# A change to a kernel

A Trainium2 kernel in raw Bass. Each change is traced through the code before it is run; then its result is given, and at the end why.

## The inputs

From the reference program:

~~~python
D_MODEL = 2048
BATCH = 1
SEQ = 256
DEPTH = 1
HEAD_DIM = 128
DIL_GROUPS = ((128, 1), (512, 4), (2048, 16))
HEADS_PER_DIL_GROUP = 4
N_HEADS_A = HEADS_PER_DIL_GROUP * len(DIL_GROUPS)
N_HEADS_B = 4
WIDTH_A = N_HEADS_A * HEAD_DIM
WIDTH_B = N_HEADS_B * HEAD_DIM
A_OUT = HEADS_PER_DIL_GROUP * HEAD_DIM
D_IN = 3 * WIDTH_A + 3 * WIDTH_B + 2 * D_MODEL
D_FF = 5632
CONV_WIDTH = 3
PLE_DIM = 256
BLOCK = 128
RMS_EPS = 1e-6
ALIBI_MAX = 8.0
N_Q_HEADS = 16
N_KV_HEADS = 2
HEAD_DIM_2 = 64
Q_PER_KV = N_Q_HEADS // N_KV_HEADS
WINDOW = 128
ATTN_WIDTH = N_Q_HEADS * HEAD_DIM_2
KV_WIDTH = N_KV_HEADS * HEAD_DIM_2
SSM_GROUP = 16
SSM_GROUPS = 32
SSM_WIDTH = SSM_GROUP * SSM_GROUPS
SSM_STATE = 64
DT_MIN = 0.001
DT_MAX = 0.1
IN_COLS = ATTN_WIDTH + 2 * KV_WIDTH + SSM_WIDTH + 2 * D_MODEL
NEG_BIG = -1e30
_drawn_inputs = setup_inputs
def setup_inputs(seed=0):
    out = dict(first_inputs(seed))
    for name, value in second_inputs(seed + 1).items():
        if name != "x":
            out[name + "_2"] = value
    return out
def setup_inputs(seed=0):
    import zlib
    import numpy as np
    out = dict(_drawn_inputs(seed))
    spreads = {}
    factors = {'conv_b': 6.741,
     'attn_norm_g_2': 8.0,
     'b_in_2': 8.0,
     'attn_sinks_2': 8.0,
     'ssm_a_re_2': 64.0,
     'ssm_a_im_2': 64.0,
     'ssm_log_dt_2': 64.0,
     'ssm_b_re_2': 64.0,
     'ssm_b_im_2': 64.0,
     'ssm_c_re_2': 64.0,
     'ssm_c_im_2': 64.0,
     'b_glu_2': 8.0,
     'ffn_norm_g_2': 5.733,
     'conv_b_2': 8.0,
     'final_norm_g_2': 7.775}
    for name, (base, spread) in spreads.items():
        noise = np.random.default_rng([zlib.crc32(name.encode()), seed]).standard_normal(out[name].shape)
        drawn = base * np.exp(spread * noise) if base else spread * noise
        out[name] = __import__('jax').numpy.asarray(drawn.astype(out[name].dtype))
    for name, factor in factors.items():
        out[name] = (out[name] * factor).astype(out[name].dtype)
    return out
~~~

## The kernel

This version passes the check below. Parts that the changes do not touch are left out, as marked.

~~~python
import math
from contextlib import ExitStack
import numpy as np
import concourse.bass as bass
from concourse import mybir
F32 = mybir.dt.float32
F32R = mybir.dt.float32r
I32 = mybir.dt.int32
ALU = mybir.AluOpType
ACT = mybir.ActivationFunctionType
AX = mybir.AxisListType
P = 128
TOK = 256
D = 2048
DT = D // P
FF = 5632
FT = FF // P
EPS = 1e-6
NEG = -1e30
PIECE_KT = 4
GROUP = 256
RING = 4
# ... lines 23 to 46 left out
TAB = {"dist0": (0, BLK), "dist1": (BLK, BLK), "dist2": (2 * BLK, BLK), "penb": (3 * BLK, BLK),
       "distw": (4 * BLK, BLK),
       "tri": (5 * BLK, P), "ident": (5 * BLK + P, P), "ones": (5 * BLK + 2 * P, P)}
# ... lines 50 to 53 left out
for _name, _n in (("g_mix_pre", 16), ("g_mix_post", 16), ("g_ffn_pre", 16), ("g_ffn_post", 16),
                  ("attn_norm_g_2", 16), ("ffn_norm_g_2", 16), ("final_norm_g_2", 16),
                  ("conv_w", 3 * 88), ("conv_b", 88), ("conv_w_2", 3 * 44), ("conv_b_2", 44),
                  ("b_in_2", 46), ("b_glu_2", 8), ("ssm_d_2", 4), ("attn_sinks_2", 16),
                  ("ssm_a_re_2", 16), ("ssm_a_im_2", 16), ("ssm_log_dt_2", 16)):
    PAR[_name] = (_at, _n)
    _at += _n
PAR_COLS = _at
class Stage:
    def __init__(self, name, slots, bodies, x, x_ready, evac):
# ... lines 64 to 70 stand in the diff
        assert self.ppb % RING == 0
    def walk(self, first):
        crossed = self.crossed if first else ()
        return list(crossed) + [(s, j) for s, n in enumerate(self.pieces) for j in range(n) if (s, j) not in crossed]
    def through(self, i, s):
        if isinstance(i, int) and i == 0:
            return max(n for n, (at, _) in enumerate(self.walk(True)) if at == s) + 1
        return i * self.ppb + sum(self.pieces[:s + 1])
def place(stages):
    piece = group = 0
    done = {"act": 0, "dve": 0}
    owner, before, last = [], [], {}
    for st in stages:
        st.piece0, st.group0, st.evac0 = piece, group, done[st.evac]
        n = st.bodies * len(st.slots)
# ... lines 86 to 92 left out
        piece += st.bodies * st.ppb
        group += n
    for st in stages:
        st.owner, st.before = owner, before
    return piece, group
def build(nc, a, out):
    with ExitStack() as ctx:
        def sb(name, shape, dt=F32, scope=ctx):
            return scope.enter_context(nc.sbuf_tensor(name, shape, dt))
        def sem(name):
            return ctx.enter_context(nc.semaphore(name))
        hT = sb("hT", [P, DT, TOK])
# ... lines 105 to 116 left out
        w_hi = sb("w_hi", [P, RING, PIECE_KT, GROUP], F32R)
        sb("before_w_lo", [P, 32])
        w_lo = sb("w_lo", [P, RING, PIECE_KT, GROUP], F32R)
# ... lines 120 to 130 left out
        COLUMNS = (1, 6)
# ... lines 132 to 134 left out
        def param(name, j):
            return par[:, PAR[name][0] + j:PAR[name][0] + j + 1]
        def param_at(name, j):
            return par[:, bass.ds(PAR[name][0] + j, 1)]
        ident, ones, tri = table("ident"), table("ones"), table("tri")
# ... lines 140 to 153 left out
        mT, eT, tmp, sg, sq_x = over(
# ... lines 155 to 157 left out
        pooled = lambda n: n - (n > 2)
        sq_slot = lambda n, k: squares_of(n)[:, 2 * k:2 * k + 2, :]
        sq_sum = lambda n: squares_of(n)[:, 4:6, :]
# ... lines 161 to 178 left out
        bank = [ctx.enter_context(nc.psum_tensor(f"bank{i}", [P, 512], F32)) for i in range(2)]
        ps_a = [ctx.enter_context(nc.psum_tensor(f"ps_a{i}", [P, 512], F32)) for i in range(2)]
        ps_t = [ctx.enter_context(nc.psum_tensor(f"ps_t{i}", [P, 512], F32)) for i in range(2)]
        ps_o = ctx.enter_context(nc.psum_tensor("ps_o", [P, 512], F32))
        ps_n = ctx.enter_context(nc.psum_tensor("ps_n", [P, 512], F32))
# ... lines 184 to 188 left out
        hi_ready, lo_ready = sem("hi_ready"), sem("lo_ready")
        piece_used = sem("piece_used")
        evacuated = {"act": sem("evac_act"), "dve": sem("evac_dve")}
        x_hi_ready = sem("x_hi_ready")
        split_ready = sem("split_ready")
        f_ready = sem("f_ready")
        consts, halved = sem("consts"), sem("halved")
        gained = sem("gained")
        resid_ready = sem("resid_ready")
# ... lines 198 to 203 stand in the diff
        gated, gated_hi = sem("gated"), sem("gated_hi")
        biased_ready = sem("biased_ready")
        v_turned, v_kept = sem("v_turned"), sem("v_kept")
        sc_ready, sc_read, s_max = sem("sc_ready"), sem("sc_read"), sem("s_max")
        p_exp, recip_ready, p_norm = sem("p_exp"), sem("recip_ready"), sem("p_norm")
        p_turned, pt_kept = sem("p_turned"), sem("pt_kept")
# ... lines 210 to 226 left out
        stored, weighted = sem("stored"), sem("weighted")
        def cols(w, kt, x0, step, at=0):
# ... lines 229 to 233 left out
        SPLIT = {}
# ... lines 235 to 253 left out
        st_out = Stage("out", pair("w_out"), 4, act_x, main_x(SPLIT["merged"]), "act")
# ... lines 255 to 269 left out
        st_down2 = Stage("down2", quad("w_down_2", FT), 2, f_x, lambda j: (f_ready, 22 + 2 * j + 2), "dve")
        stages = [st_in, st_mix, st_rest, st_branch, st_out, st_up, st_down, st_ple, st_gate,
                  st_in2, st_in2b, st_glu, st_in2c, st_branch2, st_out2, st_up2, st_down2]
        for st in (st_up, st_gate, st_up2):
            st.crossed = CROSSED
        st_in.crossed, st_in.spare, st_in.written_out, st_in.hi_first = ACROSS, ps_a, 2, 0
        st_in.late = {11: [(0, 0)], 12: [(0, 1)], 15: [(1, 0)]}
# ... lines 277 to 292 stand in the diff
            if st.banks is not None:
                kind, n = st.banks[s % len(st.banks)]
                return (bank if kind == "bank" else ps_t)[n]
            return bank[(st.group0 + s) % 2]
        def with_epilogue(eng, st, piece, epilogue, beside=None, carried=None, carry_at=None, ahead=0, late=None):
            n = len(st.slots)
            def body(i, first):
                for at, (s, j) in enumerate(st.walk(first)):
                    if not (first and at < ahead):
                        piece(i, at, s)
                    if isinstance(i, int) and beside:
                        beside(i * st.ppb + at)
                    if first and carried:
                        at0 = min(3, st.pieces[0] - 1) if carry_at is None else carry_at
                        for n_carried, one_carried in enumerate(carried if isinstance(carried, tuple) else (carried,)):
                            if at == at0 + 3 * n_carried:
                                one_carried()
                    if isinstance(i, int) and (late or st.late):
                        for e in (late or st.late).get(i * st.ppb + at, ()) if epilogue else ():
                            epilogue(*e)
                    elif j == min(3, st.pieces[s] - 1) and epilogue and not (first and s < st.lag):
                        epilogue(i if s >= st.lag else i - 1, (s - st.lag) % n)
            bodies(eng, st, body)
            if epilogue and st.lag == 2:
                return (lambda: epilogue(st.bodies - 1, n - 2)), (lambda: epilogue(st.bodies - 1, n - 1))
            return (lambda: epilogue(st.bodies - 1, n - 1)) if epilogue else None
        def stack_u(eng, m):
            k, rows = m % STATE_RING, slice(32 * (m % STATE_BLOCK), 32 * (m % STATE_BLOCK) + 32)
            at = m // STATE_BLOCK % 2
            for j, half in enumerate((u_hi, u_lo, u_hi)):
                eng.dma_start(u_stack[32 * j:32 * j + 32, k, :].bitcast(F32), half[rows, at, :].bitcast(F32)).then_inc(u_landed[k], 16)
        block = ctx.enter_context(nc.Block())
        @block.sync
        def _(sp):
            sp.dma_start(par[:, 0:DT], a["params"][:, 0:DT]).then_inc(first_landed, 16)
            for st in stages:
# ... lines 329 to 359 left out
                def matrices(n):
                    for c in which(lambda c: at_chunk(c) - 3, 4, n):
                        sp.wait_ge(piece_used, st_down.piece0)
# ... lines 363 to 367 left out
                def body(i, first, st=st):
                    at_row = [col(i) if isinstance(i, int) else sp.snap(col(i)) for _, col, _, _ in st.slots]
                    for at, (s, j) in enumerate(st.walk(first)):
                        w, _, kt, _ = st.slots[s]
                        q = st.piece0 + i * st.ppb + at
                        k = at % RING
                        n = min(PIECE_KT, kt - j * PIECE_KT)
                        if not (first and st.piece0 + at < RING):
                            sp.wait_ge(lo_ready, q - RING + 1)
                            sp.sem_inc(slots_freed, 1)
                        c0 = j * PIECE_KT * GROUP
                        sp.dma_start(w_raw[:, k, 0:n, :].rearrange("p k n -> p (k n)"),
                                     w[bass.ds(at_row[s], P), c0:c0 + n * GROUP]).then_inc(raw_landed[k], 16)
                        if st is st_in2:
                            states(at)
                        if st is st_down:
                            matrices(i * st.ppb + at)
                        if st is st_in and first and 1 <= at < 4:
                            if at == 1:
                                sp.wait_ge(x_landed[0], 16)
                            sp.dma_start(hT[:, 4 * at:4 * at + 4, :], a["xT"][:, 4 * at:4 * at + 4, :]
                                         ).then_inc(x_landed[at], 16)
                        if st is st_in and first and at == 4:
                            sp.dma_start(ones, a["tables"][:, ONES_AT:]).then_inc(ones_landed, 16)
                        if st is st_in and isinstance(i, int) and i == 1 and at == 2:
                            sp.dma_start(par[:, DT:], a["params"][:, DT:]).then_inc(par_landed, 16)
                        if st is st_in and isinstance(i, int) and i == 1 and at == 5:
                            sp.dma_start(tab[:, 0:ONES_AT], a["tables"][:, 0:ONES_AT]).then_inc(tab_landed, 16)
                        if st is st_mix and at == 0:
                            sp.dma_start(pT[:, :, :], a["pT"]).then_inc(p_landed, 16)
                bodies(sp, st, body)
            for n, (t, k) in enumerate(STORES):
                if n % 2 == 0:
                    sp.wait_ge(split_ready, at + n + 1)
                    sp.dma_start(out[:, t:t + k, :], hT[:, t:t + k, :]).then_inc(stored, 16)
            sp.wait_ge(stored, 16 * len(STORES))
        @block.tensor
        def _(pe):
            def mm(o, l, r, start, stop):
                return pe.matmul(o, l, r, start=start, stop=stop, skip_group_check=True)
            def stream(st, beside=None, inside=None):
                xh, xl = st.x
                def body(i, first):
                    for at, (s, j) in enumerate(st.walk(first)):
                        _, _, kt, x0 = st.slots[s]
                        ps = bank_of(st, i, s)
                        if j == 0 and isinstance(i, int):
                            before = st.before[st.group0 + i * len(st.slots) + s]
                            if before is not None:
                                eng, n = st.owner[before]
                                pe.wait_ge(evacuated[eng], n)
                        elif j == 0:
                            behind = 2 if st.banks is None else len(st.banks)
                            pe.wait_ge(evacuated[st.evac], st.evac0 + i * len(st.slots) + s + 1 - behind)
                        q = st.piece0 + i * st.ppb + at
                        k = at % RING
                        n = min(PIECE_KT, kt - j * PIECE_KT)
                        if first and s == 0 and st.hi_first is not None:
                            pe.wait_ge(hi_ready, q + 1)
                            for t in range(n):
                                if t % 2 == 0:
                                    pe.wait_ge(x_hi_ready, st.hi_first + 2 * j + t // 2 + 1)
                                for c in range(2):
                                    mm(ps[:, c * TOK:(c + 1) * TOK], w_hi[:, k, t, c * P:(c + 1) * P],
                                       xh[:, x0 + j * PIECE_KT + t, :], j == 0 and t == 0 and c == 0, False)
                            if inside and at:
                                inside(at - 1)
                            pe.wait_ge(lo_ready, q + 1)
                            for t in range(n):
                                for c in range(2):
                                    mm(ps[:, c * TOK:(c + 1) * TOK], w_lo[:, k, t, c * P:(c + 1) * P],
                                       xh[:, x0 + j * PIECE_KT + t, :], False, False)
                            pe.wait_ge(*st.x_ready(j))
                            for t in range(n):
                                for c in range(2):
                                    last = mm(ps[:, c * TOK:(c + 1) * TOK], w_hi[:, k, t, c * P:(c + 1) * P],
                                              xl[:, x0 + j * PIECE_KT + t, :], False, j == st.pieces[s] - 1 and t == n - 1)
                            last.then_inc(piece_used, 1)
                            if beside:
                                beside(at)
                            continue
# ... lines 449 to 454 stand in the diff
                                o = ps[:, c * TOK:(c + 1) * TOK]
                                w = w_hi[:, k, t, c * P:(c + 1) * P]
                                mm(o, w, xh[:, x, :], j == 0 and t == 0 and c == 0, False)
                                mm(o, w, xl[:, x, :], False, False)
                        if inside and at:
                            inside(at - 1)
                        pe.wait_ge(lo_ready, q + 1)
                        for t in range(n):
                            x = x0 + j * PIECE_KT + t
                            for c in range(2):
                                last = mm(ps[:, c * TOK:(c + 1) * TOK], w_lo[:, k, t, c * P:(c + 1) * P],
                                          xh[:, x, :], False, j == st.pieces[s] - 1 and t == n - 1)
                        last.then_inc(piece_used, 1)
                        if isinstance(i, int) and beside:
                            beside(i * st.ppb + at)
                bodies(pe, st, body)
                if inside:
                    inside(st.ppb - 1)
            def sum_squares(n):
                if n == 0:
                    pe.wait_ge(ones_landed, 16)
                if n == 2:
                    pe.wait_ge(quarters_added, 1)
                    mm(ps_n[:, 0:TOK], ones, eT[:, 0, :], True, False)
# ... lines 479 to 492 stand in the diff
                mm(ps_n[:, 0:TOK], ones, sq_sum(n)[:, 0, :], True, False)
                mm(ps_n[:, 0:TOK], ones, sq_sum(n)[:, 1, :], False, False)
                pe.wait_ge(sq_ready, 8 * pooled(n) + 8)
                mm(ps_n[:, 0:TOK], ones, sq_slot(n, 1)[:, 0, :], False, False)
                mm(ps_n[:, 0:TOK], ones, sq_slot(n, 1)[:, 1, :], False, True).then_inc(sum_ready, 1)
            def spread_columns(n):
                pe.wait_ge(factors_ready, COLUMNS.index(n) + 1)
                for t in range(2):
                    last = mm(ps_n[:, TOK + t * P:TOK + (t + 1) * P], col[:, t:t + 1].to_broadcast([P, P]), ident, t == 0, t == 1)
                last.then_inc(spread, 1)
            def idle(n):
                for _ in range(n):
                    mm(ps_o[:, 0:TOK], ones, table("distw")[:, 0:TOK], True, True)
            def sums_beside(n):
                return lambda piece: sum_squares(n) if piece == {0: 7, 2: 9, 5: 3}[n] else None
            def turn_values(n):
# ... lines 509 to 511 left out
                for t in range(4):
                    last = pe.transpose(ps_t[n % 2][:, t * P:(t + 1) * P],
                                        proj1[:, tile + t // 2, (t % 2) * P:(t % 2) * P + P], ident)
                last.then_inc(v_turned, 1)
            def mixer_1(n):
                if n == 4:
                    pe.wait_ge(evacuated["dve"], st_mix.evac0)
# ... lines 519 to 553 left out
                for h in which(lambda h: at_stick(h) + 6, HEADS_B, n):
# ... lines 555 to 561 left out
                    mm(ps_o[:, P:TOK], v[:, P:TOK], t_b[:, TOK:BLK], False, True).then_inc(ob_ready, 1)
                for h in which(at_stick, HEADS_B, n):
# ... lines 564 to 567 left out
                    mm(ps_a[0][:, TOK:BLK], k[:, P:TOK], q[:, P:TOK], False, True).then_inc(zb_ready, 1)
                for h in which(lambda h: at_stick(h) + 4, HEADS_B, n):
# ... lines 570 to 574 left out
                    mm(ps_t[0][:, TOK:BLK], tri, sp_b[:, TOK:BLK], False, True).then_inc(cum_ready, 1)
            def mixer_2(n):
                if n == 3:
                    sum_squares(4)
                for m in which(at_input, STATE_TILES, n):
# ... lines 580 to 586 left out
                    mm(ps_a[m % 2][:, TOK:], b_rows[0:96, ring, P:], u, False, True).then_inc(v_ready, 1)
                for m in which(lambda m: at_state(m) + 6, STATE_TILES, n):
# ... lines 589 to 595 left out
                    mm(ps_o[:, 0:TOK], cz[:, k, 1, :], xs[:, m % 2, 1, :], False, k == 3).then_inc(x_used, 1)
# ... lines 597 to 601 left out
                for h in which(at_head, HEADS_2, n):
# ... lines 603 to 607 left out
                    j, half = h // (HEADS_2 // KV_2), h % 2
                    q, k = proj2[:, Q2 + h // 2, :], kpad[:, j, half, :]
                    mm(ps_t[0][:, 0:P], q[:, 0:P], k[:, 0:P], True, True)
                    mm(ps_t[0][:, P:BLK], q[:, P:TOK], k, False, True).then_inc(sc_ready, 1)
                for h in which(lambda h: at_head(h) + 5, HEADS_2, n):
                    pe.wait_ge(p_norm, 8 + h + 1)
                    for b in range(3):
                        last = pe.transpose(ps_t[1][:, b * P:(b + 1) * P], s2_buf[:, h % 2, b * P:(b + 1) * P], ident)
                    last.then_inc(p_turned, 1)
                for h in which(lambda h: at_head(h) + 7, HEADS_2, n):
                    j, half = h // (HEADS_2 // KV_2), h % 2
# ... lines 619 to 621 left out
                    if half == 0 and h:
                        pe.wait_ge(o_kept, 8 + h // 2)
                    mm(ps_n[:, 0:P], vpad[:, j, half, 0, :], pT2_buf[:, 0:P], half == 0, half == 1)
                    mm(ps_n[:, P:TOK], vpad[:, j, half, 0, :], pT2_buf[:, P:2 * P], False, False)
                    last = mm(ps_n[:, P:TOK], vpad[:, j, half, 1, :], pT2_buf[:, 2 * P:BLK], False, half == 1)
                    if half:
                        last.then_inc(o_ready, 1)
            pe.wait_ge(zeros, 1)
            for _ in range(12):
                mm(ps_n[:, 0:TOK], rstd[:, 0:P], rstd[:, :], True, True)
            stream(st_in, sums_beside(0))
            pe.wait_ge(tab_landed, 16)
            stream(st_mix, None, mixer_1)
            stream(st_rest)
# ... lines 636 to 644 stand in the diff
            stream(st_gate)
            stream(st_in2, None, mixer_2)
            stream(st_in2b)
            stream(st_glu)
            stream(st_in2c)
            stream(st_branch2)
# ... lines 651 to 659 stand in the diff
            def hi(st):
                def piece(i, j, s):
                    q = st.piece0 + i * st.ppb + j
                    k = j % RING
                    n = min(PIECE_KT, st.slots[s][2])
                    act.wait_ge(raw_landed[k], 16 * (st.piece0 // RING + j // RING + 1) + i * (16 * st.ppb // RING))
                    if not (isinstance(i, int) and q < RING):
                        act.wait_ge(piece_used, q - RING + 1)
                    act.activation(w_hi[:, k, 0:n, :], w_raw[:, k, 0:n, :], ACT.Copy).then_inc(hi_ready, 1)
                return piece
            def ahead(st, pieces):
                for at in pieces:
                    hi(st)(0, at, st.walk(True)[at][0])
            def stream(st, epilogue=None, beside=None, carried=None, carry_at=None, ahead=0, late=None):
                return with_epilogue(act, st, hi(st), epilogue, beside, carried, carry_at, ahead, late)
            def whole(st, i, s):
                act.wait_ge(piece_used, st.piece0 + st.through(i, s))
            def square(n, j, k, src):
                if not (n == 0 and isinstance(j, int) and j < 2):
                    act.wait_ge(sq_used, 8 * pooled(n) + j - 1)
                act.activation(sq_slot(n, k), src, ACT.Square).then_inc(sq_ready, 1)
            def copy_to(st, dst, norm=None):
                def ep(i, s):
                    whole(st, i, s)
                    pair = i * len(st.slots) + s
                    ps = bank_of(st, i, s)[:, :].rearrange("p (c t) -> p c t", c=2)
                    if norm is not None:
                        square(norm, pair, s % 2, ps)
                    act.activation(dst[:, bass.ds(2 * pair, 2), :], ps, ACT.Copy).then_inc(evacuated["act"], 1)
# ... lines 689 to 695 left out
            def root(n):
                act.wait_ge(sum_ready, n + 1)
                if n in COLUMNS:
                    act.activation(col, ps_n[:, 0:2], ACT.Sqrt, bias=eps[:, 0:1], scale=1.0 / D).then_inc(std_ready, 1)
                    return
                act.activation(rstd[:, :], ps_n[:, 0:TOK], ACT.Sqrt, bias=eps[:, 0:1],
                               scale=1.0 / D).then_inc(std_ready, 1)
            def round_up(n, c):
# ... lines 704 to 711 left out
                if n in (4, 5):
                    act.wait_ge(piece_used, st.piece0 - 3 + c)
                elif n:
                    act.wait_ge(piece_used, (st_down if n == 3 else st).piece0)
                if gain is None:
                    act.activation(act_hi[:, 4 * c:4 * c + 4, :], hT[:, 4 * c:4 * c + 4, :], ACT.Copy).then_inc(x_hi_ready, 2)
# ... lines 718 to 734 left out
            def open_gates(st):
                def ep(i, s):
# ... lines 737 to 739 left out
                    act.wait_ge(evacuated["dve"], st_mix.evac0 + n + 1)
                    x = proj1[:, bass.ds(QB + 2 * n, 2), :]
                    act.activation(x, x, ACT.Tanh, scale=0.5).then_inc(gates_open, 1)
                return ep
            def round_gated(st):
                def ep(i, s):
# ... lines 746 to 749 left out
                    act.activation(act_hi[:, bass.ds(2 * pair, 2), :], proj1[:, bass.ds(GATE_A + 2 * pair, 2), :],
                                   ACT.Copy, scale=0.5).then_inc(gated_hi, 1)
                return ep
            def add_bias(st):
                def ep(i, s):
                    tile = ORDER_2[{st_in2: 0, st_in2b: 20, st_in2c: 21}[st] + s]
                    gate = tile >= GATE_AT
                    act.wait_ge(evacuated["dve"], st.evac0 + s + 1)
# ... lines 758 to 765 left out
            def mixer_1(n):
                scale = 1.0 / math.sqrt(P)
                for p in which(lambda p: LEAD + 4 + p // 2 if p < 6 else at_stick(0) + LEAD - 1, 8, n):
                    tile = (VA + 2 * p) if p < HEADS_A // 2 else VB + 2 * p - HEADS_A
                    act.wait_ge(v_turned, p + 1)
                    act.activation(proj1[:, tile:tile + 2, :], ps_t[p % 2][:, :].rearrange("p (c t) -> p c t", c=2),
                                   ACT.Copy).then_inc(v_kept, 1)
# ... lines 773 to 778 left out
                for u in which(lambda u: at_unit(u) + LEAD + 3, 8, n):
                    k = 3 * P * (u % 2 + 1)
                    act.wait_ge(recip_ready, u + 1)
                    act.activation(s_buf[:, u % 2, 0:k], s_buf[:, u % 2, 0:k], ACT.Copy,
                                   scale=small[:, 24 + u % 2:25 + u % 2]).then_inc(p_norm, 1)
                for u in which(lambda u: at_unit(u) + LEAD + 5, 8, n):
# ... lines 785 to 788 left out
                    act.activation(pT_buf[:, 0:min(k, 512)], ps_t[0][:, 0:min(k, 512)], ACT.Copy).then_inc(pt_kept, 1)
                for u in which(lambda u: at_unit(u) + LEAD + 7, 8, n):
                    act.wait_ge(o_ready, u + 1)
                    act.activation(proj1[:, QA + u // 2, (u % 2) * P:(u % 2) * P + P], ps_o[:, 0:P],
                                   ACT.Copy).then_inc(o_kept, 1)
                for h in which(lambda h: at_stick(h) + LEAD + 6, HEADS_B, n):
                    act.wait_ge(ob_ready, h + 1)
                    act.activation(proj1[:, QB + h, :], ps_o[:, 0:TOK], ACT.Copy).then_inc(ob_kept, 1)
# ... lines 797 to 804 left out
            def mixer_2(n, last_ple):
# ... lines 806 to 814 left out
                if n in (10, 30):
# ... lines 816 to 820 left out
                    act.activation(u_hi[:, :, :], proj2[:, U2 + 2 * pair:U2 + 2 * pair + 2, :], ACT.Copy).then_inc(u_rounded, 1)
# ... lines 822 to 834 left out
                for h in which(lambda h: at_head(h) + LEAD + 6, HEADS_2, n):
                    act.wait_ge(p_turned, 8 + h + 1)
                    act.activation(pT2_buf, ps_t[1][:, 0:BLK], ACT.Copy).then_inc(pt_kept, 1)
                for h in which(lambda h: at_head(h) + LEAD + 3, HEADS_2, n):
# ... lines 839 to 841 left out
                    act.activation(b[:, P:BLK], b[:, P:BLK], ACT.Copy, scale=small2[:, o + 11:o + 12]).then_inc(p_norm, 1)
                for h in which(lambda h: at_head(h) + LEAD + 8, HEADS_2, n):
                    if h % 2:
                        act.wait_ge(o_ready, 8 + h // 2 + 1)
                        act.activation(proj2[:, Q2 + h // 2, :], ps_n[:, 0:TOK], ACT.Copy).then_inc(o_kept, 1)
            def gelu_gate(st, base, func):
                def ep(i, s):
                    if s % 2 == 0:
                        return
                    i = i * (len(st.slots) // 2) + s // 2
                    act.wait_ge(evacuated["dve"], st.evac0 + 2 * i + 1)
                    if not (isinstance(i, int) and base + i == 0):
# ... lines 854 to 856 left out
            act.dma_start(hT[:, 0:4, :], a["xT"][:, 0:4, :]).then_inc(x_landed[0], 16)
# ... lines 858 to 860 left out
            act.wait_ge(par_landed, 16)
            last = stream(st_mix, open_gates(st_mix), mixer_1)
            last = stream(st_rest, open_gates(st_rest), None, last)
            stream(st_branch, round_gated(st_branch), None, last)
            def last_gated(piece):
                if piece == 1:
                    round_gated(st_branch)(st_branch.bodies, 0)
# ... lines 868 to 874 stand in the diff
            round_up(2, 1)
            def beside_up(piece):
                if piece in (5, 7):
                    round_up(2, (piece - 1) // 2)
                if piece in (7, 8):
                    for c in (2 * piece - 14, 2 * piece - 13):
                        x = slice(4 * c, 4 * c + 4)
                        act.activation(eT[:, x, :], hT[:, x, :], ACT.Square).then_inc(quarter_squared, 1)
# ... lines 883 to 885 left out
            def scan_tables(n):
                for c in which(at_chunk, 4, n):
# ... lines 888 to 890 left out
                    act.activation(b_new[0:96, :, :], b_raw[0:96, :, :], ACT.Copy).then_inc(b_rounded, 1)
# ... lines 892 to 897 left out
                for m in which(at_store, STATE_TILES, n):
                    act.wait_ge(rot_ready, m + 1)
                    act.activation(rot_new[:, m % 2, NEG_SIN, :], rot_new[:, m % 2, SIN, :], ACT.Copy,
                                   scale=-1.0).then_inc(negated, 1)
# ... lines 902 to 917 left out
            def ple(i, s):
# ... lines 919 to 922 left out
                act.activation(sg[:, :, :], bank_of(st_gate, i, s)[:, :].rearrange("p (c t) -> p c t", c=2),
                               ACT.Sigmoid).then_inc(evacuated["act"], 1)
# ... lines 925 to 937 left out
            def glu(i, s):
                whole(st_glu, i, s)
                dst, func = (glu_v, ACT.Identity) if s < 2 else (glu_g, ACT.Sigmoid)
                for c in range(2):
                    last = act.activation(dst[:, 2 * (s % 2) + c, :],
                                          bank_of(st_glu, i, s)[:, c * TOK:(c + 1) * TOK],
                                          func, bias=param("b_glu_2", 2 * s + c))
                last.then_inc(evacuated["act"], 1)
# ... lines 946 to 948 left out
            last = stream(st_out2, square_residual(st_out2, 5, evacuated["dve"], st_out2.evac0))
            last = stream(st_up2, gelu_gate(st_up2, 22, ACT.Gelu), norm_beside(5), last)
            square_6 = square_residual(st_down2, 6, evacuated["dve"], st_down2.evac0)
            def square_and_weigh(i, s):
                square_6(i, s)
                act.drain()
                pair = i * len(st_down2.slots) + s
                for c in range(2):
                    h = hT[:, bass.ds(2 * pair + c, 1), :]
                    last = act.activation(h, h, ACT.Copy, scale=param_at("final_norm_g_2", 2 * pair + c))
# ... lines 959 to 965 stand in the diff
                    act.wait_ge(split_ready, sum_split + n + 1)
                    act.dma_start(out[:, t:t + k, :], hT[:, t:t + k, :]).then_inc(stored, 16)
        @block.vector
        def _(dve):
            def lo(st):
                def piece(i, j, s):
                    q = st.piece0 + i * st.ppb + j
                    k = j % RING
                    n = min(PIECE_KT, st.slots[s][2])
                    dve.wait_ge(hi_ready, q + 1)
                    dve.tensor_tensor(w_lo[:, k, 0:n, :], w_raw[:, k, 0:n, :], w_hi[:, k, 0:n, :].bitcast(F32),
                                      ALU.subtract).then_inc(lo_ready, 1)
                return piece
            def ahead(st, pieces):
                for at in pieces:
                    lo(st)(0, at, st.walk(True)[at][0])
            def stream(st, epilogue=None, beside=None, carried=None, carry_at=None, ahead=0):
                return with_epilogue(dve, st, lo(st), epilogue, beside, carried, carry_at, ahead)
            def whole(st, i, s):
                dve.wait_ge(piece_used, st.piece0 + st.through(i, s))
# ... lines 986 to 989 left out
            def root(n):
                dve.wait_ge(std_ready, n + 1)
                if n in COLUMNS:
                    dve.reciprocal(col, col).then_inc(factors_ready, 1)
                    dve.wait_ge(spread, COLUMNS.index(n) + 1)
# ... lines 995 to 1019 left out
            def normed(src, n, c, parts=1):
                k = 4 // parts
                over = (rstd[:, :] if n else ps_n[:, TOK:]).unsqueeze(1).to_broadcast([P, k, TOK])
                for at in range(0, 4, k):
# ... lines 1024 to 1027 left out
                    dve.tensor_tensor(hT[:, x, :], hT[:, x, :], t, ALU.add).then_inc(resid_ready, k // 2)
            def scaled_to(st, dst, pair0=0):
                def ep(i, s):
                    whole(st, i, s)
                    t = (pair0 + i * len(st.slots) + s) * 2
                    dve.tensor_tensor(dst[:, bass.ds(t, 2), :],
                                      bank_of(st, i, s)[:, :].rearrange("p (c t) -> p c t", c=2),
                                      over_tokens, ALU.mult).then_inc(evacuated["dve"], 1)
                return ep
            def mixer_1(n):
                scale = 1.0 / math.sqrt(P)
                for u in which(lambda u: at_unit(u) + LEAD, 8, n):
# ... lines 1040 to 1056 left out
                    dve.tensor_scalar(small[:, 8 + u % 2:9 + u % 2], m, -scale, None, ALU.mult).then_inc(s_max, 1)
# ... lines 1058 to 1067 left out
                for h in which(lambda h: at_stick(h) + LEAD + 2, HEADS_B, n):
                    dve.wait_ge(zb_log, h + 1)
                    dve.scalar_tensor_tensor(out=sp_b[:, :], in0=z_b[:, :], scalar=0.0, in1=l_b[:, :],
                                             op0=ALU.max, op1=ALU.add).then_inc(sp_ready, 1)
                for h in which(lambda h: at_stick(h) + LEAD + 4, HEADS_B, n):
                    dve.wait_ge(cum_ready, h + 1)
                    dve.tensor_tensor(lw_b[:, :], z_b[:, :], ps_t[0][:, 0:BLK], ALU.subtract).then_inc(lw_ready, 1)
            MAG, ZR, ZI, NZR, NZI, POW = 1, 5, 6, 7, 8, 14
# ... lines 1076 to 1164 left out
            def output_matrices(step):
# ... lines 1166 to 1176 left out
                if step == 2:
                    dve.drain()
                    dve.tensor_tensor(c_new[:, :, 0, :], c_new[:, :, 0, :], c_re, ALU.add)
                    dve.tensor_tensor(c_new[:, :, 1, :], c_new[:, :, 1, :], c_im, ALU.add).then_inc(c_scaled, 1)
            def turn_tables(half):
# ... lines 1182 to 1187 left out
                for e in (2 * half, 2 * half + 1):
                    d = 1 << e
                    pc, ps = (ssm[:, POW + 2 * e + i:POW + 2 * e + i + 9:8, :].unsqueeze(3)
# ... lines 1191 to 1204 left out
            def mixer_2(n):
# ... lines 1206 to 1220 left out
                for b in which(lambda b: at_state(STATE_BLOCK * b + 3) + LEAD + 6, 4, n):
                    dve.wait_ge(x_used, STATE_BLOCK * b + 4)
                    u = proj2[:, U2 + b, :]
                    dve.scalar_tensor_tensor(out=u, in0=u, scalar=param("ssm_d_2", b), in1=ps_o[:, 0:TOK],
                                             op0=ALU.mult, op1=ALU.add).then_inc(y_kept, 1)
# ... lines 1226 to 1234 left out
                if n == at_head(0) - 1:
                    dve.wait_ge(v_turned, 9)
                    dve.tensor_copy(vtok, ps_t[0][:, 0:TOK].rearrange("p (k c) -> p k c", k=2)).then_inc(pad_ready, 1)
# ... lines 1238 to 1244 left out
                for h in which(lambda h: at_head(h) + LEAD, HEADS_2, n):
# ... lines 1246 to 1251 left out
                    dve.scalar_tensor_tensor(out=b, in0=table("distw"), scalar=-slope * HD_2 ** 0.5, in1=ps_t[0][:, 0:BLK],
                                             op0=ALU.mult, op1=ALU.add).then_inc(sc_read, 1)
# ... lines 1254 to 1293 left out
            def gated_sum(st, proj, gate0, gate1, open_gate, opened):
                n_pair = len(st.slots) // 2
                def ep(i, s):
# ... lines 1297 to 1300 left out
                    ps = bank_of(st, i, s)[:, :].rearrange("p (c t) -> p c t", c=2)
                    g0, g1 = proj[:, bass.ds(gate0 + t, 2), :], proj[:, bass.ds(gate1 + t, 2), :]
                    g = g1 if s % 2 else g0
                    dve.scalar_tensor_tensor(out=g, in0=g, scalar=1.0, in1=ps, op0=ALU.add, op1=ALU.mult
                                             ).then_inc(evacuated["dve"], 1)
# ... lines 1306 to 1317 left out
            def gated_sum_1(i, s):
# ... lines 1319 to 1323 left out
                ps = bank_of(st, i, s)[:, :].rearrange("p (c t) -> p c t", c=2)
                g0, g1 = (proj1[:, bass.ds(gate + 2 * pair, 2), :] for gate in (GATE_A, GATE_B))
                g = g1 if s % 2 else g0
                dve.scalar_tensor_tensor(out=g, in0=g, scalar=1.0, in1=ps, op0=ALU.add, op1=ALU.mult
                                         ).then_inc(evacuated["dve"], 1)
                if s % 2:
                    dve.drain()
                    dve.tensor_tensor(g0, g0, g1, ALU.add).then_inc(gated, 1)
# ... lines 1332 to 1351 left out
            def scaled_pairs(st, at):
                def ep(i, s):
                    whole(st, i, s)
                    t = ORDER_2[at + s]
                    dve.tensor_tensor(proj2[:, t:t + 2, :], bank_of(st, i, s)[:, :].rearrange("p (c t) -> p c t", c=2),
                                      over_tokens, ALU.mult).then_inc(evacuated["dve"], 1)
                return ep
            def ffn(st, base, w, b, tiles, value_conv):
                def ep(i, s):
                    whole(st, i, s)
                    ps = bank_of(st, i, s)
# ... lines 1363 to 1367 left out
                    if s == 0:
                        conv(gate_y, ps, w, b, 2 * i, tiles).then_inc(evacuated["dve"], 1)
                        return
                    if value_conv:
                        conv(val_y, ps, w, b, 2 * i + FT, tiles).then_inc(evacuated["dve"], 1)
# ... lines 1373 to 1375 left out
                    else:
                        dve.tensor_tensor(val_y[:, :, :], pair, over_tokens, ALU.mult).then_inc(evacuated["dve"], 1)
# ... lines 1378 to 1383 left out
            def add_to_residual(st):
                def ep(i, s):
                    whole(st, i, s)
                    h = hT[:, bass.ds((i * len(st.slots) + s) * 2, 2), :]
                    dve.tensor_tensor(h, h, bank_of(st, i, s)[:, :].rearrange("p (c t) -> p c t", c=2),
                                      ALU.add).then_inc(evacuated["dve"], 1)
                return ep
            def ple(i, s):
                n = i * 2 + s
                dve.wait_ge(evacuated["act"], st_gate.evac0 + n + 1)
# ... lines 1394 to 1396 left out
                dve.tensor_tensor(h, h, sg[:, :, :], ALU.add).then_inc(ple_used, 1)
# ... lines 1398 to 1429 left out
            def beside_up(piece):
# ... lines 1431 to 1442 left out
                if piece == 9:
                    dve.tensor_tensor(eT[:, 0:4, :], eT[:, 0:4, :], eT[:, 8:12, :], ALU.add)
                    dve.drain()
                    dve.tensor_tensor(eT[:, 0:2, :], eT[:, 0:2, :], eT[:, 2:4, :], ALU.add).then_inc(quarters_added, 1)
# ... lines 1447 to 1503 left out
            def gate_glu(piece):
                if piece == 2:
                    dve.wait_ge(evacuated["act"], st_glu.evac0 + 4)
# ... lines 1507 to 1511 left out
            last_out = stream(st_out2, add_to_residual(st_out2), None, last, 0)
            def up_beside(piece):
                if piece < 4:
                    round_off(5, piece)
                if piece == 2:
                    last_out()
                    dve.drain()
# ... lines 1519 to 1526 stand in the diff
                h = hT[:, t:t + k, :]
                dve.tensor_tensor(h, h, ps_n[:, TOK:].unsqueeze(1).to_broadcast([P, k, TOK]), ALU.mult).then_inc(split_ready, 1)
        @block.gpsimd
        def _(pool):
            def add_squares(n, then=None):
                for j in range(7):
                    pool.wait_ge(sq_ready, 8 * pooled(n) + j + 1)
                    if j == 0:
# ... lines 1535 to 1541 stand in the diff
                    then(7)
                pool.wait_ge(sum_ready, n + 1)
                pool.sem_inc(sq_used, 1)
            def rotations(n):
                if n == 0:
                    pool.wait_ge(turns_ready, 1)
                    pool.wait_ge(b_kept, 64)
# ... lines 1549 to 1560 left out
                pool.tensor_tensor(s, s, t[:, COS, :], ALU.add).then_inc(rot_ready, 1)
# ... lines 1562 to 1569 left out
            def add_gained(n, src, gain, st, beside=None):
                def scale(j):
                    pool.wait_ge(evacuated["act"], st.evac0 + j + 1)
# ... lines 1573 to 1580 left out
            def turned(j):
                first, end = {2: (0, 5), 3: (5, 10), 4: (10, 16)}.get(j, (0, 0))
# ... lines 1583 to 1655 left out
~~~

## The check

Each version is built for the chip and then run in the instruction-level simulator with its race detector on. The run must end, and the outputs must be finite and agree with the reference within bounds. A version can fail by a data race, a semaphore race, a deadlock, NaN or inf, wrong values, a read of memory that it has not written, or a refusal by the build. The simulator fills memory that was never written with NaN and refuses most reads of bytes that still belong to an earlier tile. The race detector takes semaphore waits and drains, with what follows from them, as order. Queue order serves between TensorE's matmuls and transposes, except in the row-tile case below; on another engine it does not order a compute instruction's write after an earlier compute instruction's read, whatever the distance. It also counts as data races, when nothing orders them, two engines on one PSUM bank and 32-partition quadrant, reads included; two matmuls from different row tiles of one tiling mode into one bank and quadrant; and two Pool instructions in which different Q7 cores both read or both write the same 16 partitions, the cores being counted from each operand's start partition. A wait on an engine's compute instruction covers its earlier compute instructions. Most reads of SBUF or PSUM bytes last written under another tensor's name are refused, padding included.

## Change 1, to the kernel above

~~~diff
--- before.py
+++ after.py
@@ -64,7 +64,7 @@
         self.name, self.slots, self.bodies = name, slots, bodies
         self.x, self.x_ready, self.evac = x, x_ready, evac
         self.crossed, self.spare, self.late, self.hi_first = (), None, {}, None
-        self.written_out = 1
+        self.written_out, self.left_first = 1, 0
         self.banks, self.lag = None, 1
         self.pieces = [-(-kt // PIECE_KT) for _, _, kt, _ in slots]
         self.ppb = sum(self.pieces)
@@ -198,6 +198,7 @@
         sq_ready, sq_used = sem("sq_ready"), sem("sq_used")
         sum_ready, std_ready = sem("sum_ready"), sem("std_ready")
         factors_ready, spread = sem("factors_ready"), sem("spread")
+        left_ready, left_added, left_squared = sem("left_ready"), sem("left_added"), sem("left_squared")
         quarter_squared, quarters_added = sem("quarter_squared"), sem("quarters_added")
         gate_act = sem("gate_act")
         gates_open = sem("gates_open")
@@ -277,16 +278,20 @@
         st_up.crossed, st_up.spare, st_up.hi_first = ACROSS, ps_a, 8
         st_up.late = {13: [(0, 0)], 15: [(0, 1)]}
         st_down.written_out = 2
+        st_out.left_first = st_down2.left_first = 1
         st_ple.written_out, st_ple.late = 2, {g + 3: [(g // 4, g % 4)] for g in range(5)}
         st_gate.crossed, st_gate.spare, st_gate.written_out, st_gate.hi_first = ACROSS, ps_t, 2, 16
         st_in2.crossed, st_in2.spare, st_in2.hi_first = ACROSS, ps_t, 24
         place(stages)
         def bodies(eng, st, body):
+            end = st.bodies - st.left_first
             for i in range(st.written_out):
                 body(i, i == 0)
-            if st.bodies > st.written_out:
-                with eng.Fori(st.written_out, st.bodies) as i:
+            if end > st.written_out:
+                with eng.Fori(st.written_out, end) as i:
                     body(i, False)
+            if st.left_first:
+                body(end, False)
         def bank_of(st, i, s):
             if st.spare and isinstance(i, int) and i == 0 and s < 2:
                 return st.spare[s]
@@ -449,6 +454,19 @@
                         if first and s == 0 and st.x_ready:
                             pe.wait_ge(*st.x_ready(j))
                         pe.wait_ge(hi_ready, q + 1)
+                        if st.left_first and isinstance(i, int) and i == st.bodies - 1 and (s, j) == (len(st.slots) - 1, st.pieces[s] - 1):
+                            pe.wait_ge(lo_ready, q + 1)
+                            for c in range(2):
+                                o = ps[:, c * TOK:(c + 1) * TOK]
+                                for t in range(n):
+                                    x = x0 + j * PIECE_KT + t
+                                    mm(o, w_hi[:, k, t, c * P:(c + 1) * P], xh[:, x, :], False, False)
+                                    mm(o, w_hi[:, k, t, c * P:(c + 1) * P], xl[:, x, :], False, False)
+                                for t in range(n):
+                                    x = x0 + j * PIECE_KT + t
+                                    last = mm(o, w_lo[:, k, t, c * P:(c + 1) * P], xh[:, x, :], False, t == n - 1)
+                                last.then_inc(piece_used if c else left_ready, 1)
+                            continue
                         for t in range(n):
                             x = x0 + j * PIECE_KT + t
                             for c in range(2):
@@ -479,14 +497,16 @@
                     mm(ps_n[:, 0:TOK], ones, eT[:, 1, :], False, True).then_inc(sum_ready, 1)
                     return
                 if n in COLUMNS:
-                    for k in range(4):
+                    for k in range(3):
                         if k == 0:
                             pe.wait_ge(sq_used, 8 * pooled(n) + 7)
+                        if k == 1:
+                            pe.wait_ge(left_squared, COLUMNS.index(n) + 1)
                         if k == 2:
                             pe.wait_ge(sq_ready, 8 * pooled(n) + 8)
-                        sq = sq_sum(n)[:, k, :] if k < 2 else sq_slot(n, 1)[:, k - 2, :]
+                        sq = sq_slot(n, 1)[:, k - 1, :] if k else sq_sum(n)[:, 0, :]
                         for t in range(2):
-                            last = mm(ps_n[:, t:t + 1], sq[:, t * P:(t + 1) * P], ones[:, 0:1], k == 0 and t == 0, k == 3)
+                            last = mm(ps_n[:, t:t + 1], sq[:, t * P:(t + 1) * P], ones[:, 0:1], k == 0 and t == 0, k == 2)
                     last.then_inc(sum_ready, 1)
                     return
                 pe.wait_ge(sq_used, 8 * pooled(n) + 7)
@@ -636,9 +656,9 @@
             stream(st_branch)
             stream(st_out)
             sum_squares(1)
-            idle(2)
+            idle(1)
             spread_columns(1)
-            idle(4)
+            idle(5)
             stream(st_up, sums_beside(2))
             stream(st_down)
             stream(st_ple, lambda piece: sum_squares(3) if piece == 0 else None)
@@ -651,9 +671,8 @@
             stream(st_out2)
             stream(st_up2, sums_beside(5))
             stream(st_down2)
-            idle(2)
             sum_squares(6)
-            idle(3)
+            idle(1)
             spread_columns(6)
         @block.scalar
         def _(act):
@@ -868,7 +887,14 @@
             last = stream(st_out, copy_to(st_out, mT, 1), last_gated)
             act.preload_act_table(ACT.Sqrt)
             ahead(st_up, range(3))
-            last()
+            end = st_out.bodies - 1
+            ps = bank_of(st_out, end, 1)
+            act.wait_ge(left_ready, 1)
+            act.wait_ge(sq_used, 8 * pooled(1) + 6)
+            act.activation(sq_slot(1, 1)[:, 0, :], ps[:, 0:TOK], ACT.Square).then_inc(left_squared, 1)
+            whole(st_out, end, 1)
+            act.activation(sq_slot(1, 1)[:, 1, :], ps[:, TOK:], ACT.Square).then_inc(sq_ready, 1)
+            act.activation(mT[:, 14:16, :], ps[:, :].rearrange("p (c t) -> p c t", c=2), ACT.Copy).then_inc(evacuated["act"], 1)
             root(1)
             ahead(st_up, (3,))
             round_up(2, 0)
@@ -959,7 +985,15 @@
                 last.then_inc(weighted, 1)
             last = stream(st_down2, square_and_weigh, None, last)
             act.preload_act_table(ACT.Sqrt)
-            last()
+            act.wait_ge(sq_used, 8 * pooled(6) + 6)
+            act.wait_ge(left_added, 1)
+            act.activation(sq_slot(6, 1)[:, 0, :], hT[:, 14, :], ACT.Square).then_inc(left_squared, 1)
+            act.wait_ge(evacuated["dve"], st_down2.evac0 + 8)
+            act.activation(sq_slot(6, 1)[:, 1, :], hT[:, 15, :], ACT.Square).then_inc(sq_ready, 1)
+            act.drain()
+            for t in (14, 15):
+                last = act.activation(hT[:, t, :], hT[:, t, :], ACT.Copy, scale=param("final_norm_g_2", t))
+            last.then_inc(weighted, 1)
             root(6)
             for n, (t, k) in enumerate(STORES):
                 if n % 2:
@@ -1519,8 +1553,13 @@
                 if piece == 7:
                     root(5)
             last = stream(st_up2, ffn(st_up2, 22, "conv_w_2", "conv_b_2", FT, False), up_beside)
-            last = stream(st_down2, add_to_residual(st_down2), None, last)
-            last()
+            stream(st_down2, add_to_residual(st_down2), None, last)
+            end = st_down2.bodies - 1
+            ps = bank_of(st_down2, end, 3)
+            dve.wait_ge(left_ready, 2)
+            dve.tensor_tensor(hT[:, 14, :], hT[:, 14, :], ps[:, 0:TOK], ALU.add).then_inc(left_added, 1)
+            whole(st_down2, end, 3)
+            dve.tensor_tensor(hT[:, 15, :], hT[:, 15, :], ps[:, TOK:], ALU.add).then_inc(evacuated["dve"], 1)
             root(6)
             for t, k in STORES:
                 dve.wait_ge(weighted, (t + k + 1) // 2)
@@ -1535,7 +1574,11 @@
                         pool.tensor_copy(sq_sum(n), sq_slot(n, 0)).then_inc(sq_used, 1)
                     else:
                         pool.wait_ge(sq_used, 8 * pooled(n) + j)
-                        pool.tensor_tensor(sq_sum(n), sq_sum(n), sq_slot(n, j % 2), ALU.add).then_inc(sq_used, 1)
+                        last = pool.tensor_tensor(sq_sum(n), sq_sum(n), sq_slot(n, j % 2), ALU.add)
+                        if j == 6 and n in COLUMNS:
+                            pool.drain()
+                            last = pool.tensor_tensor(sq_sum(n)[:, 0, :], sq_sum(n)[:, 0, :], sq_sum(n)[:, 1, :], ALU.add)
+                        last.then_inc(sq_used, 1)
                     if then:
                         then(j)
                 if then:
~~~

### Trace

1. The diff, hunk by hunk.
- `Stage.__init__`: new attribute `left_first`, default 0.
- Semaphores: `left_ready`, `left_added`, `left_squared`.
- `bodies`: with `left_first` set on `st_out` and `st_down2`, the last body is written out after a shortened `Fori`.
- PE `stream`: the last piece of the last body runs by halves `c`; half 0 increments `left_ready`, half 1 `piece_used`.
- `sum_squares` for n in `COLUMNS` = (1, 6): three terms instead of four.
- PE tail: `idle` counts change around `spread_columns`.
- ACT after `st_out`: `last()` becomes two half squares and a copy to `mT[:, 14:16, :]`.
- ACT after `st_down2`: `last()` becomes two squares of `hT` tiles 14 and 15, then their weighing.
- DVE after `st_down2`: `last()` becomes two half adds into `hT`.
- Pool `add_squares`: at j = 6, for n in `COLUMNS`, a drain and a fold of `sq_sum` row 1 into row 0.

2. Loop trips. `st_out` has 4 bodies and `written_out` 1, so `end = 3`: body 0, `Fori(1, 3)`, then `body(3, False)`. Four bodies run, as before. `st_down2` has 2 bodies: `end = 1`, `end > st.written_out` is false, then `body(1, False)`. In body 3 the integer `i` takes the branch `st.before[st.group0 + i * len(st.slots) + s]`, an index within the 8 groups. How `before` is filled is left out. On SP, `col(i)` gets an integer and `q = piece0 + 3*8 + at` is the same count as the loop gave. Does ACT's beside callback fire again? `last_gated` acts only at piece 1, and body 3 gives 24 to 31, so no.

3. Piece counts. Is `piece_used` still one per piece? `last.then_inc(piece_used if c else left_ready, 1)` gives one increment at c = 1, and the `continue` skips the ordinary one. The skipped `inside` and `beside` matter only if given; `stream(st_out)` and `stream(st_down2)` on PE give neither. `left_ready` reaches 1 in `st_out` and 2 in `st_down2`, and the waits are for 1 on ACT and 2 on DVE, so each value has one possible incrementer.

4. Accumulation. Every matmul of the special piece has start False, with j = 3 in `st_out` (j = 10 in `st_down2`, 44 tiles in pieces of 4). The group was opened at j = 0 with start on c = 0 only; per the Trainium skill's PSUM page, that clears the bits of the whole bank, and half 1 then overwrites at its first write. Regrouping by half keeps all three products hi·hi, hi·lo, lo·hi. Values stay right.

5. Deadlock at the end of `st_out`? ACT first runs `ahead(st_up, range(3))`. The last of these waits for `piece_used >= st_up.piece0 + 2 - 4 + 1 = piece0 - 1`, which does not need the last `st_out` piece. That piece's `hi` was issued earlier in the stream. PE's wait `lo_ready, q + 1` depends on DVE's subtract, which needs only `hi_ready`. Then `left_ready` 1 arrives. No cycle appears.

6. The squares buffer. For n = 1, `pooled(1) = 1`; ACT waits `sq_used >= 14`. Pool reaches 14 after its j = 5 add, the last reader of slot 1 before the new write. Pool's j = 6 add reads slot 0, so no clash. It then drains and folds row 1 into row 0, and increments to 15. PE's k = 0 waits for 15 and reads row 0; k = 1 waits `left_squared >= 1` and reads slot 1 row 0; k = 2 waits `sq_ready >= 16` and reads row 1. All 16 tiles are summed: row 0 holds 14 of them, slot 1 the last two. For n = 6, `pooled(6) = 5`, and the counts are 46, 47, 48 with `left_squared >= 2`. These agree.

7. Which PSUM bytes does the early ACT square read, and who else is in that bank? `ps = bank_of(st_out, 3, 1)` is one of `bank0`/`bank1`, a tensor `[P, 512]` F32, that is 2048 bytes per partition: exactly one bank. The early read is `ps[:, 0:TOK]`, columns 0 to 255, all four quadrants. PE's half c = 1 writes `ps[:, 256:512]` of the same bank and, with 128 output rows, the same four quadrants.

8. Is anything placed between them? PE's order in the special piece is: 8 hi matmuls and 4 lo matmuls for c = 0, the last one incrementing `left_ready`; then at once 12 matmuls for c = 1, the last incrementing `piece_used`. There is no PE wait between the halves. ACT runs
`act.wait_ge(left_ready, 1)`
`act.wait_ge(sq_used, 8 * pooled(1) + 6)`
`act.activation(sq_slot(1, 1)[:, 0, :], ps[:, 0:TOK], ACT.Square)`
and only afterwards `whole(st_out, end, 1)`. Could `sq_used >= 14` order the c = 1 matmuls before the read? It comes from Pool's j = 5 add, which follows `sq_ready` for pair 5, and so hangs on earlier pieces. It says nothing of the final piece. Could PE be held after the read? `left_squared` is first waited on in `sum_squares(1)`, after the stream. So the square and the 12 matmuls are unordered in both directions.

9. Do disjoint columns save it? The Trainium skill's PSUM page states that two engines on one bank and quadrant at once collide even when they touch disjoint columns, and that the guard must be by bank and quadrant, not address. The check counts such a pair as a data race. The time also fits: 12 matmuls of 256 columns follow immediately, while ACT is released by the first half's completion. The read overlaps them.

10. The same shape recurs at the end. `dve.wait_ge(left_ready, 2)` releases DVE's add of `ps[:, 0:TOK]` while PE writes columns 256 to 511 for c = 1; `whole(st_down2, end, 3)` comes after that add. This is a second, later instance on VectorE.

11. The rest of the tail. ACT squares `hT` tile 14 after `left_added`, tile 15 after `evac0 + 8`, drains, and scales in place; DVE's final multiply waits on `weighted`. PE's `idle` writes `ps_o` and only changes spacing. Both close.

12. Weighing. Counts, trips, sums and the squares buffer hold. The half-bank read against the running second half is ordered by no line, on every schedule, and comes first in `st_out`. Forecast: the race detector reports a PSUM bank conflict between ACT and PE on that bank.

Verdict before the run: it fails with a data race (chance of passing: 4 in 100).

### Result

The version failed with a data race.

~~~text
PsumBankConflict: PSUM bank conflict (core 0): Activation READ(bank1) and the earlier PE WRITE(bank1) both use PSUM bank 1, partitions 0-31, and nothing orders them: the earlier instruction is PE instruction #5164 and engine Activation is only synchronized with PE instructions through #5152.
Prior Instruction I-6450 :  PE Matmult out=[dt.float32@bank1_set+256:[[512, 128], [1, 256]]] in=[dt.float32r@act_hi_set+3840:[[4096, 128], [1, 256]], dt.float32r@w_lo_set+3968:[[4096, 128], [1, 128]]] start_tensor_calc=False stop_tensor_calc=True tile_size=(128, 128) tile_position=(0, 0)  update:S[piece_used]++1
Current Instruction I-18086 : ACT Activation wait:S[sq_used]>=14 out=[dt.float32@tab_set+512:[[2304, 128], [1, 256]]] in=[dt.float32@bank1_set:[[512, 128], [1, 256]], 0, 1, 0] func=ActivationFunctionType.Square  update:S[left_squared]++1
~~~

## Trying a fix

Steps 7 to 9 found this fault. In the message, Activation's square, waiting `sq_used` >= 14, reads bank1; PE #5164, the Matmult that increments `piece_used`, writes bank1+256. Activation is synchronized only through PE #5152, twelve matmuls earlier, the one incrementing `left_ready`. Step 10 names the VectorE twin.

~~~diff
--- before.py
+++ after.py
@@ -284,4 +284,5 @@
         st_in2.crossed, st_in2.spare, st_in2.hi_first = ACROSS, ps_t, 24
         place(stages)
+        left_half = ps_t[1][:, TOK:]
         def bodies(eng, st, body):
             end = st.bodies - st.left_first
@@ -455,8 +456,10 @@
                             pe.wait_ge(*st.x_ready(j))
                         pe.wait_ge(hi_ready, q + 1)
-                        if st.left_first and isinstance(i, int) and i == st.bodies - 1 and (s, j) == (len(st.slots) - 1, st.pieces[s] - 1):
+                        apart = st.left_first == 1 and isinstance(i, int) and i == st.bodies - 1 and s == len(st.slots) - 1
+                        halves = (ps[:, 0:TOK], left_half if apart else ps[:, TOK:])
+                        if apart and j == st.pieces[s] - 1:
                             pe.wait_ge(lo_ready, q + 1)
                             for c in range(2):
-                                o = ps[:, c * TOK:(c + 1) * TOK]
+                                o = halves[c]
                                 for t in range(n):
                                     x = x0 + j * PIECE_KT + t
@@ -471,7 +474,7 @@
                             x = x0 + j * PIECE_KT + t
                             for c in range(2):
-                                o = ps[:, c * TOK:(c + 1) * TOK]
+                                o = halves[c]
                                 w = w_hi[:, k, t, c * P:(c + 1) * P]
-                                mm(o, w, xh[:, x, :], j == 0 and t == 0 and c == 0, False)
+                                mm(o, w, xh[:, x, :], j == 0 and t == 0 and (c == 0 or apart), False)
                                 mm(o, w, xl[:, x, :], False, False)
                         if inside and at:
@@ -481,5 +484,5 @@
                             x = x0 + j * PIECE_KT + t
                             for c in range(2):
-                                last = mm(ps[:, c * TOK:(c + 1) * TOK], w_lo[:, k, t, c * P:(c + 1) * P],
+                                last = mm(halves[c], w_lo[:, k, t, c * P:(c + 1) * P],
                                           xh[:, x, :], False, j == st.pieces[s] - 1 and t == n - 1)
                         last.then_inc(piece_used, 1)
@@ -894,6 +897,7 @@
             act.activation(sq_slot(1, 1)[:, 0, :], ps[:, 0:TOK], ACT.Square).then_inc(left_squared, 1)
             whole(st_out, end, 1)
-            act.activation(sq_slot(1, 1)[:, 1, :], ps[:, TOK:], ACT.Square).then_inc(sq_ready, 1)
-            act.activation(mT[:, 14:16, :], ps[:, :].rearrange("p (c t) -> p c t", c=2), ACT.Copy).then_inc(evacuated["act"], 1)
+            act.activation(sq_slot(1, 1)[:, 1, :], left_half, ACT.Square).then_inc(sq_ready, 1)
+            act.activation(mT[:, 14, :], ps[:, 0:TOK], ACT.Copy)
+            act.activation(mT[:, 15, :], left_half, ACT.Copy).then_inc(evacuated["act"], 1)
             root(1)
             ahead(st_up, (3,))
@@ -1560,5 +1564,5 @@
             dve.tensor_tensor(hT[:, 14, :], hT[:, 14, :], ps[:, 0:TOK], ALU.add).then_inc(left_added, 1)
             whole(st_down2, end, 3)
-            dve.tensor_tensor(hT[:, 15, :], hT[:, 15, :], ps[:, TOK:], ALU.add).then_inc(evacuated["dve"], 1)
+            dve.tensor_tensor(hT[:, 15, :], hT[:, 15, :], left_half, ALU.add).then_inc(evacuated["dve"], 1)
             root(6)
             for t, k in STORES:
~~~

The whole last group of `st_out` and of `st_down2` keeps half 0 in its own bank and puts half 1 in `ps_t[1]`, opened by its own start. The early reads then share no bank with running matmuls. Semaphore counts stay. The risk is another user of `ps_t[1]` in left-out lines; earlier readers are covered by the `hi_ready`, `lo_ready` and evacuation waits, and later writers likely follow `hi_ready` of `st_up` piece 3. A hidden second fault also remains possible. Chance of passing: 86 in 100.

The patched version passed the check.

The run confirms that nothing else fails once half 1 of the last group sits in `ps_t[1]`; the patched version was not run on a chip. The patch cures the fault and keeps the early reads. It gives up a half bank and one joint ACT copy. That `ps_t[1]` is free rested partly on left-out lines, as the forecast said. The VectorE hunk was not tested alone.

## Why change 1 failed

The check's rule and the PSUM page of the Trainium skill decide by bank × quadrant, not by address, so one half of a bank cannot be handed to another engine while PE goes on writing the other half in the same quadrants. Before the change, `last()` read only after `whole`.

A chip would be harmed where the two overlap: the PSUM page measured `PSUM_COLLISION` and mostly wrong reads for a matmul against a ScalarE read, at disjoint columns too. A chip run of this version: not run.

The trace in hindsight. The forecast was right. Steps 8 and 9 decided it, and they hold.

Step 7's "one of `bank0`/`bank1`" rested on `st.banks`, whose setting for `st_out` may be left out; the message names bank1. Step 2 left the filling of `before` open; the patched version keeps those lookups and passed, so nothing there fails the check.

The second instance in step 10 was not reported, since the run stopped at the first. It follows by the same rule, and the patched version removes it too.

To carry over. When a change lets an engine read one half of a PSUM tile early, check whether PE may still be writing the other half of the same bank and quadrants. The rule covers any two engines, reads included, and whatever else lies in that bank; an order between the two accesses or different quadrants would satisfy it. A semaphore on the first half does not order the read against the second half's matmuls.
